# A change to a kernel

A Trainium2 kernel in Tile. Each change is traced through the code before it is run; then its result is given, and at the end why.

## The inputs

From the reference program:

~~~python
D_MODEL = 1024
BATCH = 1
SEQ = 1024
DEPTH = 1
RET_HEADS = 4
RET_DK = 128
RET_DV = 256
RET_CHUNK = 128
NSA_HEADS = 8
NSA_KV_GROUPS = 2
NSA_GROUP_HEADS = NSA_HEADS // NSA_KV_GROUPS
NSA_DK = 64
CMP_BLOCK = 32
CMP_STRIDE = 16
CMP_HIDDEN = 256
SEL_BLOCK = 64
SEL_TOPK = 8
WINDOW = 512
D_FF = 2816
CONV_W = 3
EPS = 1e-6
NEG = -1e30
FORCE = 1e9
IN_SIZES = (RET_HEADS * RET_DK, RET_HEADS * RET_DK, RET_HEADS * RET_DV, RET_HEADS * RET_DV,
            NSA_HEADS * NSA_DK,
            NSA_KV_GROUPS * NSA_DK, NSA_KV_GROUPS * NSA_DK, NSA_KV_GROUPS * NSA_DK,
            NSA_KV_GROUPS * NSA_DK, NSA_KV_GROUPS * NSA_DK, NSA_KV_GROUPS * NSA_DK,
            3 * NSA_HEADS, D_MODEL, D_MODEL)
N_IN = sum(IN_SIZES)
_first_inputs = first_inputs
_narrow_inputs = first_inputs
D_MIX = D_MODEL
D_RWKV = D_MIX // 2
D_S5 = D_MIX - D_RWKV
RWKV_HEAD = 64
N_RWKV_HEADS = D_RWKV // RWKV_HEAD
LORA_W = 64
LORA_A = 64
LORA_G = 128
S5_CH = 16
S5_STATE = 64
def setup_inputs(seed=0):
    out = dict(first_inputs(seed))
    for name, value in second_inputs(seed + 1).items():
        if name != "x":
            out[name + "_2"] = value
    return out
def setup_inputs(seed=0):
    import zlib
    import numpy as np
    out = dict(_drawn_inputs(seed))
    spreads = {}
    factors = {'cmp_b1_v': 3.581,
     'b_ada_2': 8.0,
     'rw_w2_2': 8.0,
     'rw_a0_2': 8.0,
     'rw_a2_2': 4.957,
     'rw_k_k_2': 23.07,
     'rw_k_a_2': 7.902,
     'rw_lnx_w_2': 32.166,
     'rw_lnx_b_2': 200.0,
     's5_a_re_2': 64.0,
     's5_a_im_2': 64.0,
     's5_log_dt_2': 64.0,
     's5_b_re_2': 64.0,
     's5_b_im_2': 64.0,
     's5_c_re_2': 64.0,
     's5_c_im_2': 64.0,
     's5_b_glu_2': 28.746,
     's5_gain_2': 24.631}
    for name, (base, spread) in spreads.items():
        noise = np.random.default_rng([zlib.crc32(name.encode()), seed]).standard_normal(out[name].shape)
        drawn = base * np.exp(spread * noise) if base else spread * noise
        out[name] = __import__('jax').numpy.asarray(drawn.astype(out[name].dtype))
    for name, factor in factors.items():
        out[name] = (out[name] * factor).astype(out[name].dtype)
    return out
~~~

## The kernel

This version passes the check below. Parts that the changes do not touch are left out, as marked.

~~~python
import math
from contextlib import ExitStack
import numpy as np
import concourse.bass as bass
import concourse.tile as tile
from concourse import mybir
F32 = mybir.dt.float32
F32R = mybir.dt.float32r
AF = mybir.ActivationFunctionType
OP = mybir.AluOpType
AX = mybir.AxisListType
PSUM = bass.MemoryType.PSUM
DRAM = bass.MemoryType.DRAM
S = 1024
D = 1024
KT = D // 128
# ... lines 17 to 27 left out
def host_constants():
# ... lines 29 to 46 left out
    late = j > cur[:, :, None]
    c["keep"] = (~(forced | late)).astype(f).reshape(128, 128)
    c["force"] = np.where(late, -FORCE, np.where(forced, FORCE, 0.0)).astype(f).reshape(128, 128)
# ... lines 50 to 79 left out
class Banks:
    def __init__(self, g, cx):
        self.pools = [cx.enter_context(g.pool(f"mb{i}", b, space=PSUM)) for i, b in enumerate((2, 2, 1))]
# ... lines 83 to 94 left out
class Ctx:
    def __init__(self, tc, I, ctx):
        self.tc, self.nc, self.I, self.ctx = tc, tc.nc, I, ctx
# ... lines 98 to 103 left out
        self.W = None
        self.n_ins = 0
        self.WX = None
        self.n_w = 0
        self.more = None
    def pool(self, name, bufs=1, side=None, space=None):
# ... lines 110 to 115 left out
    def alloc(self, name, bufs=1, side=None):
        kw = {} if side is None else {"side": side}
        return self.tc.alloc_tile_pool(name=name, bufs=bufs, reuse_waits="tile", **kw)
    def fill(self, pool, at=0):
# ... lines 120 to 127 left out
    def params(self, key, items):
        nc = self.nc
        rows = [(lab, math.prod(ap.shape) // 128) for lab, ap in items]
        n = sum(r for _, r in rows)
        cols = self.C.tile([128, n], F32, name="pc_" + key)
        with self.pool("pr") as pool:
            raw = pool.tile([n, 128], F32, name="raw_" + key)
            r0 = 0
            out = {}
            for (lab, r), (_, ap) in zip(rows, items):
                nc.sync.dma_start(raw[r0:r0 + r], ap)
# ... lines 139 to 141 left out
            self.transpose(ps[:, :n], raw)
            nc.vector.tensor_copy(cols, ps[:, :n])
        return out
    def transpose(self, out, x):
        n = x.shape[0]
        return self.nc.tensor.transpose(out, x, self.ident[:n, :n])
    def wload(self, srcs, kt=KT, pool=None):
        nc = self.nc
        W = pool or self.W
        m = KT if pool is None else kt
# ... lines 152 to 154 left out
        raw = (self.WX if third else W).tile([128, m, 128], F32, name="wraw", bufs=1 if third else nb)
        hi = W.tile([128, m, 128], F32R, name="whi", bufs=nb)
        lo = W.tile([128, m, 128], F32R, name="wlo", bufs=nb)
        c = 0
        for src in srcs if isinstance(srcs, (list, tuple)) else [srcs]:
            n = src.shape[1]
            nc.sync.dma_start(raw[:, :kt, c:c + n], src.rearrange("(k p) n -> p k n", p=128))
            c += n
        nc.scalar.activation(hi[:, :kt], raw[:, :kt], AF.Copy)
        nc.gpsimd.tensor_sub(lo[:, :kt], raw[:, :kt], hi[:, :kt].bitcast(F32))
        return hi, lo
    def wload2(self, srcs, pool, kt=KT):
        nc = self.nc
        hi = pool.tile([128, kt, 256], F32R, name="w2hi")
        lo = pool.tile([128, kt, 256], F32R, name="w2lo")
        for e, src in enumerate(srcs):
            raw = self.W.tile([128, KT, 128], F32, name="wraw", bufs=2)
            nc.sync.dma_start(raw[:, :kt], src.rearrange("(k p) n -> p k n", p=128))
            sl = slice(e * 128, (e + 1) * 128)
# ... lines 174 to 181 stand in the diff
        i = 0
        last = 3 * kt - 1
        for x, y in ((0, 0), (1, 0), (0, 1)):
# ... lines 185 to 196 stand in the diff
        hi = pool.tile(list(src.shape), F32R, name=name + "_h")
        lo = pool.tile(list(src.shape), F32R, name=name + "_l")
        nc.scalar.activation(hi, src, AF.Copy)
        (eng or nc.vector).tensor_sub(lo, src, hi.bitcast(F32))
        return hi, lo
    def evac(self, t, out, ps):
        return (self.nc.vector.tensor_copy if t else self.nc.scalar.copy)(out, ps)
    def square_sum(self, acc, x, first, tp, scale=1.0):
        nc = self.nc
        if first:
            nc.scalar.activation(acc, x, AF.Square, scale=scale)
        else:
            sq = tp.tile([128, 512], F32, name="nsq", tag="ct", bufs=2)
            nc.scalar.activation(sq, x, AF.Square, scale=scale)
            nc.vector.tensor_add(acc, acc, sq)
    def token_sums(self, accs, bank):
        ss = bank()
        out = []
        for j, acc in enumerate(accs):
            for i in range(4):
                self.nc.tensor.matmul(ss[:, 4 * j + i:4 * j + i + 1], acc[:, i * 128:(i + 1) * 128], self.ones[:, 0:1], start=True, stop=True)
            out.append(ss[:, 4 * j:4 * j + 4])
        return out
    def rsqrt(self, r, x, scale, eps):
        nc = self.nc
        nc.vector.tensor_scalar(r, x, scale, eps, op0=OP.mult, op1=OP.add)
        nc.scalar.activation(r, r, AF.Sqrt)
        nc.vector.reciprocal(r, r)
    def products(self):
        ins = self.nc.cur_bb.bb.instructions
# ... lines 227 to 232 stand in the diff
    def bank_pn(self):
        return self.PN.tile([128, 512], F32, name="pn")
    def over_partitions(self, r, bank):
        rb = bank()
        for i in range(4):
            self.transpose(rb[:, i * 128:(i + 1) * 128], r[:, i:i + 1].to_broadcast([128, 128]))
        return rb
    def rstd(self, xs, tp, eps, bank):
        acc = tp.tile([128, 512], F32, name="nacc", bufs=1)
        for k, x in enumerate(xs):
            self.square_sum(acc, x, k == 0, tp)
        ss, = self.token_sums([acc], bank)
        r = self.small()
        self.rsqrt(r, ss, 1.0 / (128 * len(xs)), eps)
        return self.over_partitions(r, bank)
    def scaled(self, get, rb, gain, out, tp=None, shift=None, split=lambda x: x, order=lambda x: x):
        nc = self.nc
        for k in range(KT):
# ... lines 251 to 258 left out
            else:
                nc.scalar.activation(hi, h, AF.Identity, bias=shift[:, k:k + 1], scale=1.0)
                nc.vector.scalar_tensor_tensor(lo, h, shift[:, k:k + 1], hi.bitcast(F32), op0=OP.add, op1=OP.subtract)
    def stream(self, src, hf, pool, bufs=3):
        def get(k):
            t = pool.tile([128, 512], F32, name="st", bufs=bufs)
# ... lines 265 to 267 left out
def side_by_side(tc, groups, fill, m, lag, slack, loose=(), more=0):
    parts = []
    for x in groups:
        ps = [[]]
# ... lines 272 to 279 left out
    for p in range(len(c0)):
        n0 = sum(len(x) for x in c0[:p])
        order += [(n0 + k, y) for k, y in enumerate(c0[p])]
        order += [(n0 + k + lag + 0.5, y) for k, y in enumerate(c1[p])]
        n0 -= len(c0[p - 1]) if p else 0
        order += [(n0 + PRE0 + PRE1 * k + 0.25 if p else -9 + k, y) for k, y in enumerate(pre[p])]
    order.sort(key=lambda x: x[0])
    no_sync = mybir.DependencyInfo(mybir.DependencyClass.NoSync, mybir.DependencyReason.DATA)
    j = 0.0
    for pos, y in order:
# ... lines 290 to 293 left out
        for f in fill[a:b]:
            tc.add_manual_dep(f, y[-1].name, no_sync, reason="side by side")
        e = a - 1 - slack
        if e >= 0 and not any(l <= a < l + 60 for l in loose):
            for i in y:
                tc.add_manual_dep(i, fill[e].name, no_sync, reason="side by side")
# ... lines 300 to 303 left out
class Nsa:
# ... lines 305 to 318 left out
    def cmp_proj(self, tp):
        g = self.g
        self.kc2 = [tp.tile([128, 2, 512], F32, name=f"kc2{i}") for i in range(2)]
        for kv, c in ((0, C_KCR), (1, C_VCR)):
            def ev(t, ps, kv=kv):
                for gr in range(2):
                    r = slice(gr * 64, gr * 64 + 64)
                    for o in range(2):
                        g.evac(o, self.kc2[kv][o * 64:o * 64 + 64, gr, t * 256:(t + 1) * 256], ps[r, o::2])
            g.proj(self.w_in[:, c:c + 128], self.a, ev)
    def values_gates(self, tp):
        g, nc, w_in = self.g, self.g.nc, self.w_in
        w = [tp.tile([128, KT, 280], F32R, name=f"vw{x}") for x in "hl"]
        for c0, c, n in ((0, C_VS, 128), (128, C_VW, 128), (256, C_NG, 24)):
            raw = g.W.tile([128, KT, 128], F32, name="wraw", bufs=2)[:, :, :n]
            nc.sync.dma_start(raw, w_in[:, c:c + n].rearrange("(k p) n -> p k n", p=128))
            hi, lo = (z[:, :, c0:c0 + n] for z in w)
            nc.scalar.activation(hi, raw, AF.Copy)
            nc.gpsimd.tensor_sub(lo, raw, hi.bitcast(F32))
# ... lines 338 to 344 left out
                v1 = g.st.tile([128, 512], F32, name="st").rearrange("p (i b c) -> p i b c", i=4, b=2)
# ... lines 346 to 356 left out
    def compress(self, tp):
        g, nc, I, par = self.g, self.g.nc, self.g.I, self.par
        for kv, nm in ((0, "k"), (1, "v")):
            w1 = tp.tile([128, 16, 256], F32, name="cw1")
            w2 = g.st.tile([128, 512], F32, name="st")[:, :128].rearrange("p (j n) -> p j n", j=2)
            nc.sync.dma_start(w1, I["cmp_w1_" + nm][0].rearrange("(l p) n -> p l n", p=128))
            nc.sync.dma_start(w2, I["cmp_w2_" + nm][0].rearrange("(j p) n -> p j n", p=128))
            im = tp.tile([128, 16, 126], F32, name="cim")
            pos, b1 = par["pos_" + nm], par["b1_" + nm]
# ... lines 366 to 370 left out
            for j in range(2):
# ... lines 372 to 374 left out
                nc.scalar.activation(hid[:, j], ps, AF.Gelu_apprx_tanh, bias=b1[:, j:j + 1], scale=1.0)
            c32 = g.st.tile([128, 512], F32, name="st")[:64, :128].rearrange("p (j n) -> p j n", j=2)
# ... lines 377 to 396 left out
    def group_proj(self, gr):
# ... lines 398 to 402 left out
        def ev(t, ps):
# ... lines 404 to 412 left out
        g.proj(pair(C_KS, C_KW), a, ev)
        for j in range(2):
            def ev(t, ps, j=j):
                sl = slice(t * 512, (t + 1) * 512)
                for e in range(2):
# ... lines 418 to 422 left out
                    nc.scalar.activation(q[r, sl], ps[r], AF.Copy, scale=sc)
# ... lines 424 to 428 left out
                v = g.st.tile([128, 512], F32, name="st").rearrange("p (i c) -> p i c", i=4)
# ... lines 430 to 432 left out
        g, nc, tp, ap = self.g, self.g.nc, self.tp, self.ap
# ... lines 434 to 468 left out
        g, nc, tp = self.g, self.g.nc, self.tp
        sb = [tp.tile([128, S if b == 0 else 640], F32, name=f"s{b}", bufs=5 - (b == 0)) for _ in range(4)]
        st = tp.tile([128, 3, 4], F32, name="ast")
# ... lines 472 to 492 left out
        g, nc, tp = self.g, self.g.nc, self.tp
        for kt in range(n // 128):
# ... lines 495 to 507 left out
        g, nc, tp = self.g, self.g.nc, self.tp
# ... lines 509 to 548 left out
def gate_out(g, a, w_in, c, dst, n):
    def ev(t, ps):
        o = g.st.tile([128, 512], F32, name="st")
# ... lines 552 to 556 left out
    tp, p1, p2, p3 = P["tp"], P["p1"], P["p2"], P["p3"]
# ... lines 558 to 561 left out
    for e, (nm, c) in enumerate((("rq", C_RQ), ("rk", C_RK))):
# ... lines 563 to 574 left out
        ps = g.PM.tile([128, 512], F32, name="mm")
# ... lines 576 to 580 left out
        pk = p1.tile([128, 4, 128], F32, name="r1")
# ... lines 582 to 585 left out
        pi = p1.tile([128, 4, 128], F32, name="r1")
# ... lines 587 to 596 left out
        ps = p2.tile([128, 256], F32, name="r2")
# ... lines 598 to 625 left out
            pt = p1.tile([128, 4, 128], F32, name="r1")
# ... lines 627 to 630 left out
def retention(g, a, w_in, gn_g, D_, yp, side_job, rest, early):
    with ExitStack() as cx:
        P = {n: cx.enter_context(g.pool("r" + n)) for n in ("vp", "tp")}
# ... lines 634 to 658 left out
def merge(g, D_, I, yn):
# ... lines 660 to 662 left out
    M = [([], []) for _ in range(2)]
    yb = [[], []]
    with g.pool("gt") as gp, g.pool("mgr") as rp:
        yr = load_split(g, rp, D_["yr"], KT, "yr")
        for n in range(KT):
            def ev(t, ps):
# ... lines 669 to 672 left out
            g.proj(I["w_nsa_o"][0][:, n * 128:(n + 1) * 128], yn, ev, kt=4)
        for n in range(KT):
            def ev(t, ps):
# ... lines 676 to 681 left out
                M[t][0].append(hi)
                M[t][1].append(lo)
            g.proj(I["w_ret_o"][0][:, n * 128:(n + 1) * 128], yr, ev)
    return M, Mp
def out1(g, D_, M, hf, acc, tp, bank, into=None):
    nc = g.nc
    sl = slice(hf * 512, (hf + 1) * 512)
    with g.pool("ox", side="right") as xp:
# ... lines 690 to 694 left out
        for n in range(KT):
            def ev(_, ps):
                px = bank()
                for i in range(4):
                    g.transpose(px[:, i * 128:(i + 1) * 128], xs[i][:, n * 128:(n + 1) * 128])
                x = into[n] if into else g.st.tile([128, 512], F32, name="st")
# ... lines 701 to 704 left out
                g.square_sum(acc, x, n == 0, tp)
            g.proj(g.I["w_out"][0][:, n * 128:(n + 1) * 128], M[hf], ev, nt=1)
# ... lines 707 to 714 left out
def first_norm(g, gain, a):
    nc = g.nc
    with g.pool("xl", 8) as lp, g.pool("xs", 2) as tp, g.pool("xlp", 4, space=PSUM) as pp:
        tiles = []
# ... lines 719 to 724 left out
        for i, x in enumerate(tiles):
# ... lines 726 to 730 left out
            if i % 4 == 3:
                sl = slice((i - 3) * 128, (i + 1) * 128)
                for k in range(KT):
# ... lines 734 to 737 left out
                    nc.scalar.activation(hi, ps, AF.Copy, scale=gain[:, k:k + 1])
# ... lines 739 to 743 left out
def merged(x, y):
    out = []
    for z in (x, y):
        n = sum(w for w, _ in z)
# ... lines 748 to 751 left out
    return [z[1:] for z in sorted(out, key=lambda z: z[0])]
def skewed(x):
    t, p = x[0::2], x[1::2]
    out = t[:SKEW]
    for k, y in enumerate(p):
        out += t[k + SKEW:k + SKEW + 1] + [y]
    return out
def beside_attention(tc, parts, fill):
    order = list(parts[0][0])
    for j, (_, s, w, v) in enumerate(parts):
        order += merged(s, skewed(w))
        order += merged(skewed(v), parts[j + 1][0]) if j + 1 < len(parts) else skewed(v)
    total = sum(w for w, _ in order)
    no_sync = mybir.DependencyInfo(mybir.DependencyClass.NoSync, mybir.DependencyReason.DATA)
    n = len(fill) - HEAD
    c, done = 0.0, HEAD
    for w, y in order:
        c += w
        to = HEAD + int(n * c / total)
        if y:
            for f in fill[done:to]:
                tc.add_manual_dep(f, y[-1].name, no_sync, reason="beside the attention")
            done = to
def nsa_phase(g, par, D_):
    I = g.I
    w_in, gab = I["w_in"][0], D_["gab"]
    hp = g.alloc("hp", side="right")
    a = tuple([hp.tile([128, S], F32R, name=f"h{x}{k}") for k in range(KT)] for x in "hl")
    g.st = g.alloc("st", 3)
    g.W = g.alloc("W")
# ... lines 782 to 786 left out
    fill = [(24 + 2 * h + e, c + 128 * h) for h in range(EARLY) for e, c in enumerate((C_RQ, C_RK))]
    fill += [(n, cols[n]) for n in [*range(8), *range(16, 24), *range(8, 16)]]
    with ExitStack() as cx:
# ... lines 790 to 795 left out
        N.tp = cx.enter_context(g.pool("at", 2))
        for n, b in (("pct", 1), ("pth", 2), ("ptl", 2)):
            N.tp.tile([128, 512], F32R, name=n, bufs=b)
        for gr in range(2):
# ... lines 800 to 805 left out
            beside_attention(g.tc, parts, g.products())
    return a, hp, lambda: [gate_out(g, a, w_in, c, gab, n) for n, c in fill[sum(CUT):]]
def block1(g, par, D_, side_job):
    I = g.I
    a, hp, rest = nsa_phase(g, par, D_)
    with g.pool("mgy") as yp:
        r, yn = retention(g, a, I["w_in"][0], par["gn_g"], D_, yp, side_job, rest, EARLY)
        hp.release()
        m = merge(g, D_, I, yn)
    g.WX = g.alloc("WX")
# ... lines 816 to 824 left out
    t = pool.tile([128, 514], F32, name="at", bufs=2)
    I = g.I
# ... lines 827 to 831 left out
def s5_prep(g, I, T, bank, raw):
    nc, tc = g.nc, g.tc
    V, P = nc.vector, nc.gpsimd
    with ExitStack() as cx:
        tp = cx.enter_context(g.pool("s5p", 1, side="right"))
# ... lines 837 to 842 stand in the diff
        A = tp.tile([128, 2, 16], F32, name="s_A")
        V.tensor_copy(A, ps[:, 0:32].rearrange("p (r q) -> p r q", r=2))
        ar, ai = A[:, 0], A[:, 1]
        dt = small("dt")
        for b in range(2):
# ... lines 848 to 854 left out
        V.tensor_scalar(n, n, MAGIC, None, op0=OP.subtract)
# ... lines 856 to 859 left out
        V.tensor_scalar(h, r, 0.5, None, op0=OP.mult)
# ... lines 861 to 866 left out
        V.scalar_tensor_tensor(sn, sn, 1.0, h, op0=OP.add, op1=OP.mult)
        V.tensor_scalar(cs, cs, 1.0, None, op0=OP.add)
        ur, ui, cm = (small(k) for k in ("ur", "ui", "cm"))
        V.scalar_tensor_tensor(ui, sn, 2.0, cs, op0=OP.mult, op1=OP.mult)
        V.scalar_tensor_tensor(cm, sn, -2.0, sn, op0=OP.mult, op1=OP.mult)
        V.tensor_scalar(ur, cm, 1.0, None, op0=OP.add)
# ... lines 873 to 890 left out
        def cmul(E1, E2, o_re, o_im, a, b, shape, nm):
            m = [bp.tile([128, 640], F32, name=f"s_m{i}") for i in range(4)]
# ... lines 893 to 906 left out
        V.memset(PW[:, 1, :, 0], 0.0)
        V.tensor_copy(PW[:, 0, :, 1], br)
        V.tensor_copy(PW[:, 1, :, 1], bi)
        for k in range(2, 5):
            cmul(V, V, PW[:, 0, :, k], PW[:, 1, :, k], (PW[:, 0, :, k - 1], PW[:, 1, :, k - 1]), (br, bi), (16,), "pw")
# ... lines 912 to 920 stand in the diff
        V.tensor_scalar(BB[:, 2], BB[:, 1], -1.0, None, op0=OP.mult)
        ba = [bp.tile([128, 16, 4, 16], F32, name=f"s_ba{i}", tag=f"s_big{i}") for i in range(2)]
        for q in range(2):
            hs = slice(q * 8, q * 8 + 8)
            w4 = lambda z: z[:, hs, :, None].to_broadcast([128, 8, 4, 16])
# ... lines 926 to 928 left out
        st = bp.tile([128, 4, 128], F32, name="s_st")
        yield
        V.memset(st, 0.0)
        for a4 in range(4):
            for ri in range(2):
                ps = bank()
                for k in range(4):
                    g.transpose(ps[0:64, k * 128:(k + 1) * 128], ba[ri][:, a4 * 4 + k].rearrange("p s c -> p (s c)"))
                for b in range(2):
                    r = slice(b * 64, b * 64 + 64)
                    g.evac(b, st[r, :, r], ps[0:64].rearrange("p (a q) -> p a q", a=4)[:, :, r])
                nc.sync.dma_start(binv[:, a4 * 4:a4 * 4 + 4, ri], st)
# ... lines 941 to 956 stand in the diff
            hs = slice(q * 8, q * 8 + 8)
            w9 = lambda z: z[:, hs, :, None].to_broadcast([128, 8, 5, 16])
            c9 = lambda z: z[:, hs, None, :].to_broadcast([128, 8, 5, 16])
            cmul(V, V, ca[0][:, hs], ca[1][:, hs], (w9(PW[:, 0]), w9(PW[:, 1])), (c9(CC[:, 0]), c9(CC[:, 1])), (8, 5, 16), "ca")
        yield
# ... lines 962 to 966 left out
        K = bp.tile([128, 16, 2, 4, 16], F32, name="s_K")
        V.memset(K, 0.0)
        for b in range(2):
            H = bp.tile([16, 16, 4, 16], F32, name="s_H")
            rr = slice(b * 64, (b + 1) * 64)
            for q in range(2):
                ps = bank()
# ... lines 974 to 985 left out
        Cd = bp.tile([128, 16, 2, 4, 16], F32, name="s_K")
        V.memset(Cd, 0.0)
        for ri, nm in enumerate(("car", "cai")):
            for b in range(2):
                V.tensor_copy(Cd[b * 64:(b + 1) * 64, :, b], ca[ri][b * 64:(b + 1) * 64, :, 1:5])
            nc.sync.dma_start(T[nm], Cd.rearrange("p a b s c -> p (a b s c)"))
        yield
        for _ in range(2):
            V.tensor_mul(mag, mag, mag)
            cmul(V, V, ur, ui, (ur, ui), (ur, ui), (16,), "u")
        E = [bp.tile([128, 16, 129], F32, name=f"s_E{i}") for i in range(2)]
# ... lines 997 to 1012 left out
        rho = bp.tile([128, 16, 129], F32, name="s_rho")
# ... lines 1014 to 1017 left out
def s5_main(g, U, T, par, carry, first, dst, bank):
    nc, I = g.nc, g.I
    V, P = nc.vector, nc.gpsimd
    with ExitStack() as cx:
        zp = cx.enter_context(g.pool("s5z", side="right"))
        zz = zp.tile([128, 4, 512], F32, name="zz")
        with g.pool("s5t", 1, side="right") as tb, g.pool("s5w", 1, side="right") as wk:
            for q in range(4):
# ... lines 1026 to 1030 left out
                ps = bank()
                for a in range(4):
                    g.transpose(ps[:, a * 128:(a + 1) * 128], U[:, q * 4 + a])
# ... lines 1034 to 1036 left out
                pr = [bank(), bank()]
                for ri in range(2):
                    for a in range(4):
                        nc.tensor.matmul(pr[ri][:, a * 128:(a + 1) * 128], bn[:, a, ri], uT[:, a], start=True, stop=True)
# ... lines 1041 to 1049 left out
                for ri in range(2):
                    if first:
                        P.memset(Z[ri][:, :, 0:1], 0.0)
                    else:
                        P.tensor_copy(Z[ri][:, :, 0:1], carry[:, ri, q * 4:q * 4 + 4, None])
# ... lines 1055 to 1078 left out
                ps = bank()
# ... lines 1080 to 1091 left out
        for n in range(4):
            ps = bank()
            for s in range(4):
                g.transpose(ps[:, s * 128:(s + 1) * 128], zz[:, s, n * 128:(n + 1) * 128])
            g.evac(n % 2, zT[n], ps)
# ... lines 1097 to 1099 left out
        for n in range(4):
            w = g.wload(I["s5_w_glu_2"][0][:, n * 128:(n + 1) * 128], 4, gw)
            ps = bank()
            g.mm3(ps, w, hl, 0, 4)
            nc.scalar.activation(o5[n], ps, AF.Sigmoid, bias=par["b_glu"][:, n:n + 1], scale=1.0)
            V.tensor_mul(o5[n], o5[n], zT[n])
        rb = g.rstd(o5, zq, EPS, bank)
# ... lines 1107 to 1115 left out
def rwkv_half(g, hf, zd, I, par, Sc, dst, banks, groups):
    nc, tc = g.nc, g.tc
    V, P, A = nc.vector, nc.gpsimd, nc.scalar
    with ExitStack() as cx:
        tp = cx.enter_context(g.pool("wt", 1, side="right"))
# ... lines 1121 to 1136 left out
        def unit_pair(p, hb, AR, kk, k1, bp_, kp, zvs, PP, bon, Sp):
            def bank():
                groups[hb].append(g.products())
                return banks.chain(hb)
            g.products()
# ... lines 1142 to 1144 left out
            pg = [bank(), bank()]
            for h in range(2):
                for u in range(2):
                    for n, src in enumerate((kk, k1)):
# ... lines 1149 to 1167 left out
            for u in range(2):
                tk = slice(t0 + u * 128, t0 + (u + 1) * 128)
                ps = bank()
                for n, src in enumerate((bp_, kp, zvs)):
                    g.transpose(ps[:, n * 128:(n + 1) * 128], src[:, tk])
                ps = ps[:, 0:384].rearrange("p (n k) -> p n k", n=3)
                A.copy(TM[0:64, u, 0:3], ps[0:64])
                A.copy(TM[64:128, u, 1], ps[64:128, 0])
                A.copy(TM[64:128, u, 0:4:3], ps[64:128, 1:3])
            for l in range(5):
# ... lines 1178 to 1181 left out
                px = bank()
# ... lines 1183 to 1188 left out
                pt = bank()
# ... lines 1190 to 1197 left out
            for u in range(2):
                for c in range(2):
                    n = 4 * hb + 2 * u + c
                    r, o = rows[c], rows[1 - c]
                    px, pz = bank(), bank()
# ... lines 1203 to 1207 left out
                    groups[hb].append(g.products())
                    RS = G[r, :, u, 0, a_[c]]
                    A.copy(RS, px[r, 0:128].rearrange("p (h k) -> p h k", h=2))
                    for h in range(2):
                        nc.tensor.matmul(pz[r, h * 64:h * 64 + 64], TT[r, u, h], RS[:, h], start=True, stop=True)
                    groups[hb].append(g.products())
# ... lines 1214 to 1222 left out
                    A.copy(yv[o, u], px[o, 0:128].rearrange("p (h k) -> p h k", h=2))
# ... lines 1224 to 1231 left out
            A.activation(rs, rs, AF.Sqrt)
# ... lines 1233 to 1236 left out
            pt = bank()
# ... lines 1238 to 1240 left out
            for c in range(2):
                A.activation(t1.rearrange("p (i c t) -> p i c t", c=2, t=64)[:, :, c],
                             pt[:, 0:256].rearrange("p (i c t) -> p i c t", c=2, t=64)[:, :, 1 - c],
                             AF.Identity, bias=par["lnx_b"][:, p:p + 1], scale=par["lnx_w"][:, p:p + 1])
            P.tensor_tensor(t1, t1, bon[:, t0:t0 + 256], op=OP.add)
            pg = bank()
            nc.tensor.matmul(pg[:, 0:256], lg2[:, p * 128:(p + 1) * 128], z13[:, t0:t0 + 256], start=True, stop=True)
            V.tensor_tensor(t1, t1, pg[:, 0:256], op=OP.mult)
            groups[hb].append(g.products())
            return t1
        def bank():
            groups[2].append(g.products())
            return banks.side()
# ... lines 1254 to 1258 left out
        A.activation(z12[0:64], z12[0:64], AF.Tanh)
        A.activation(z13, z13, AF.Sigmoid)
        g.products()
        for p in range(4):
# ... lines 1263 to 1269 left out
            ps = bank()
            nc.tensor.matmul(ps, lw2[0:64, fs], z12[0:64], start=True, stop=True)
            sw = tp.tile([128, 512], F32, name="sw", tag="sw")
            A.activation(sw, ps, AF.Sigmoid, bias=par["w0"][:, p:p + 1], scale=1.0)
            ps = bank()
            nc.tensor.matmul(ps, lw2[64:128, fs], z12[64:128], start=True, stop=True)
            aa = tp.tile([128, 512], F32, name="aa")
            A.activation(aa, ps, AF.Sigmoid, bias=par["a0"][:, p:p + 1], scale=1.0)
# ... lines 1278 to 1280 left out
            for ex, sc in ((PP, -EM), (PI, EM)):
                V.memset(ex[:, :, 0:1], 0.0)
                A.activation(ex[:, :, 1:65], sw3, AF.Exp, scale=sc)
# ... lines 1284 to 1288 left out
            A.activation(sq, kk, AF.Square)
# ... lines 1290 to 1295 left out
            ps = bank()
            nc.tensor.matmul(ps, bones, rk, start=True, stop=True)
            V.tensor_tensor(bon, zv, ps, op=OP.mult)
            ps = bank()
# ... lines 1300 to 1303 left out
            A.activation(rn, rn, AF.Sqrt)
            V.reciprocal(rn, rn)
            A.copy(sq.rearrange("p (n k) -> p n k", k=64), rn[:, :, None].to_broadcast([128, 8, 64]))
            ps = bank()
# ... lines 1308 to 1321 left out
            bp_ = tp.tile([128, 512], F32, name="bp", tag="sq")
# ... lines 1323 to 1333 left out
            groups[2].append(g.products())
# ... lines 1335 to 1340 left out
class Ffn:
    def __init__(self, g, D_, par):
        self.g, self.D, self.par = g, D_, par
        self.A = g.alloc("FA")
        self.P = P = g.alloc("F")
        self.h = tuple([P.tile([128, 512], F32R, name=f"f{x}{k}") for k in range(KT)] for x in "hl")
        self.x = [P.tile([128, 512], F32, name=f"fx{k}") for k in range(KT)]
        small = P.tile([128, 128], F32, name="carry")
        self.carry = small[:, 0:44].rearrange("p (f c) -> p f c", c=2)
        self.zc, self.s5c = small[:, 44:58], small[:, 64:96].rearrange("p (a b) -> p a b", a=2)
        self.Sc = P.tile([128, 4, 2, 64], F32, name="Sc")
# ... lines 1352 to 1357 stand in the diff
        g = self.g
        ss, = g.token_sums([acc], g.bank_pn)
        self.r[key] = g.small()
        g.rsqrt(self.r[key], ss, 1.0 / D, EPS)
    def norm(self, kind, hf):
        g = self.g
        rb = g.over_partitions(self.r[kind, hf], g.bank_pn)
        gain, shift = (self.par["norm_ffn"], None) if kind == 1 else (self.ad["sc_f"], self.ad["sh_f"])
        if hf:
            g.scaled(g.stream(self.D["x1" if kind == 1 else "x4"], hf, g.st), rb, gain, self.h, shift=shift)
        else:
            g.scaled(lambda k: self.x[k], rb, gain, self.h, self.P, shift)
    def conv_gelu(self, hf, f):
        g, nc, P = self.g, self.g.nc, self.P
        cw, cb = self.par["conv_w"], self.par["conv_b"]
        at = P.tile([128, 514], F32, name="at", bufs=2)
# ... lines 1374 to 1377 left out
        g.proj(g.I["w_up"][0][:, f * 128:(f + 1) * 128], self.h, lambda t, ps: nc.scalar.copy(at[:, 2:], ps), nt=1)
# ... lines 1379 to 1386 left out
    def up(self, kind, hf, f, j, last):
        g, nc, P, I = self.g, self.g.nc, self.P, self.g.I
# ... lines 1389 to 1391 left out
        else:
            c = P.tile([128, 512], F32, name="ct", bufs=2)
            g.proj(I["ffn_w_gate_2"][0][:, f * 128:(f + 1) * 128], self.h, lambda t, ps: nc.scalar.activation(c, ps, AF.Silu), nt=1)
            w = I["ffn_w_up_2"][0][:, f * 128:(f + 1) * 128]
        hi = self.A.tile([128, 512], F32R, name=f"ah{j}")
        lo = self.A.tile([128, 512], F32R, name=f"al{j}")
        def ev(t, ps):
            nc.vector.tensor_tensor(c, c, ps, op=OP.mult)
            nc.scalar.activation(hi, c, AF.Copy)
            (nc.vector if last else nc.gpsimd).tensor_sub(lo, c, hi.bitcast(F32))
        g.proj(w, self.h, ev, nt=1)
        return hi, lo
    def down(self, kind, hf, f0, nf, n, A):
        g, nc, I, P = self.g, self.g.nc, self.g.I, self.P
        wd = (I["w_down"] if kind == 1 else I["ffn_w_down_2"])[0]
# ... lines 1407 to 1412 stand in the diff
            else:
                nc.vector.scalar_tensor_tensor(x, ps, self.ad["g_f"][:, n:n + 1], x, op0=OP.mult, op1=OP.add)
            if f0 + nf == NF:
# ... lines 1416 to 1423 stand in the diff
            for j in range(nf):
                hi, lo = self.up(kind, hf, f0 + j, j, j == nf - 1)
                A[0].append(hi)
                A[1].append(lo)
                yield
            if f0 + nf == NF:
                self.accs = [self.acc(n) for n in ("nacc", "nacc2")[:3 - kind]]
            for n in range(KT):
                self.down(kind, hf, f0, nf, n, A)
                yield
    def to_block2(self, hf, hp=None):
        g, nc = self.g, self.g.nc
        m1, m2 = g.token_sums(self.accs, g.bank_pn)
        r1, r2, q = g.small(), g.small(), g.small()
        g.rsqrt(r1, m1, 1.0 / D, EPS)
        nc.vector.tensor_mul(q, r1, r1)
        nc.vector.tensor_mul(q, q, m2)
        g.rsqrt(r2, q, 1.0 / D, EPS)
        nc.vector.tensor_mul(r2, r2, r1)
        gs = g.small((128, KT))
        nc.vector.tensor_mul(gs, self.par["norm_final"], self.ad["sc_m"])
        a = self.h if hp is None else tuple([hp.tile([128, 512], F32R, name=f"m{x}{k}") for k in range(KT)] for x in "hl")
        g.scaled(lambda k: self.x[k], g.over_partitions(r2, g.bank_pn), gs, a, self.P, self.ad["sh_m"], by_chunk, by_step)
        return a, r1
    def x3(self, hf, r1):
        g, nc = self.g, self.g.nc
        rb = g.over_partitions(r1, g.bank_pn)
        for k in range(KT):
            x = self.x[k]
            nc.vector.scalar_tensor_tensor(x, x, self.par["norm_final"][:, k:k + 1], rb, op0=OP.mult, op1=OP.mult)
            nc.sync.dma_start(self.D["x3"][k * 128:(k + 1) * 128, hf * 512:(hf + 1) * 512], x)
            yield
    def to_tokens(self, x, n):
# ... lines 1457 to 1466 stand in the diff
        self.rstd_of(self.accs[0], (3, hf))
        r = self.r[3, hf]
        for i in range(4):
            o = self.o[:, i]
            if i % 2:
                nc.vector.tensor_scalar(o, o, r[:, i:i + 1], None, op0=OP.mult)
            else:
                nc.scalar.activation(o, o, AF.Copy, scale=r[:, i:i + 1])
            nc.sync.dma_start(dst[hf * 512 + i * 128:hf * 512 + (i + 1) * 128, :], o)
def by_chunk(x):
    return x.rearrange("p (j s) -> p j s", s=4)
def by_step(x):
    return x.rearrange("p (s j) -> p j s", s=4)
class Mixer:
# ... lines 1481 to 1487 stand in the diff
            for m in range(2):
                if m:
# ... lines 1490 to 1495 stand in the diff
                    for b in range(2):
# ... lines 1497 to 1502 stand in the diff
        tp = self.F.P
        for n in range(14):
            zr = tp.tile([128, 514], F32, name="at", bufs=2)[:, 1:]
            if hf == 0:
                nc.gpsimd.memset(zr[:, 0:1], 0.0)
            else:
                nc.gpsimd.tensor_copy(zr[:, 0:1], self.zc[:, n:n + 1])
            g.proj(w[:, n * 128:(n + 1) * 128], a, lambda t, ps: nc.scalar.copy(by_chunk(zr[:, 1:]), by_step(ps)), nt=1)
# ... lines 1511 to 1514 left out
            with g.tc.issue_after(mark.ins):
                next(beside, None)
            nc.vector.scalar_tensor_tensor(d, d, self.par["mu"][:, n:n + 1], zr[:, 1:], op0=OP.mult, op1=OP.add)
            nc.sync.dma_start(self.D["zd"][n * 128:(n + 1) * 128, hf * 512:(hf + 1) * 512], d)
    def mix(self, hf, U, T):
        ts = slice(hf * 512, (hf + 1) * 512)
        s5_main(self.g, U.rearrange("p a b s c -> p a (b s c)"), T, self.par, self.s5c, hf == 0, self.D["mix"][512:1024, ts], self.banks.any)
# ... lines 1522 to 1524 left out
    def out(self, hf, acc):
        g, nc = self.g, self.g.nc
        ts = slice(hf * 512, (hf + 1) * 512)
        with g.pool("mo", side="right") as mp:
            get = g.stream(self.D["mix"], hf, g.st)
            M = ([], [])
            for k in range(KT):
                hi, lo = g.split(mp, f"mo{k}", get(k))
                M[0].append(hi)
                M[1].append(lo)
            get = g.stream(self.D["x3"], hf, g.st)
            for n in range(KT):
                def ev(t, ps):
                    x = get(n) if hf else self.F.x[n]
                    if not hf:
                        nc.sync.dma_start(x, self.D["x3"][n * 128:(n + 1) * 128, ts])
                    nc.vector.scalar_tensor_tensor(x, ps, self.ad["g_m"][:, n:n + 1], x, op0=OP.mult, op1=OP.add)
                    if hf:
                        nc.sync.dma_start(self.D["x4"][n * 128:(n + 1) * 128, ts], x)
                    g.square_sum(acc, x, n == 0, self.F.P)
                g.proj(g.I["w_out_2"][0][:, n * 128:(n + 1) * 128], M, ev, nt=1)
# ... lines 1546 to 1548 left out
FREE = (16, 15)
def second_part(g, D_, par, par2, ad, merged, dst):
    m, mp = merged
    F = Ffn(g, D_, par)
    F.ad, F.fin = ad, par2["fin"]
    cx = ExitStack()
    banks = Banks(g, cx)
    F.bank = banks.any
    M = Mixer(g, D_, F, par2, ad, banks)
    T = s5_tables(g)
    def take(it, n=999):
        for _ in range(n):
            if next(it, it) is it:
                return
    def u_tile():
        up = g.alloc("U", side="right")
        return up, up.tile([128, 16, 2, 4, 16], F32, name="U")
    def out2(hf):
        acc = F.acc("nacc2")
        M.out(hf, acc)
        F.rstd_of(acc, (2, hf))
    g.more = banks
    raw = s5_raw(g, F.P)
    acc = F.acc()
    take(out1(g, D_, m, 0, acc, F.P, banks.any, F.x))
    F.rstd_of(acc, (1, 0))
    acc = F.acc()
    o1 = out1(g, D_, m, 1, acc, F.P, banks.any)
    take(o1, 2)
    F.norm(1, 0)
    take(o1)
    F.rstd_of(acc, (1, 1))
    mp.release()
# ... lines 1582 to 1590 stand in the diff
    f11 = F.steps(1, 1)
# ... lines 1592 to 1608 stand in the diff
    n = len(fill)
    a, r1 = F.to_block2(1)
    g.products()
    x3 = F.x3(1, r1)
    M.z_proj(1, a, x3)
# ... lines 1614 to 1624 stand in the diff
        g.products()
        take(f20, 54 - FREE[1])
# ... lines 1627 to 1634 stand in the diff
        F.finish(0, dst)
        take(f21)
        F.finish(1, dst)
    cx.close()
    F.P.release()
    F.A.release()
def ada(g, par, I, tp):
# ... lines 1642 to 1646 left out
    for m in range(12):
        acc = tp.tile([128, 512], F32, name="ada_a")
        for k in range(KT):
            raw = tp.tile([128, 512], F32, name="ada_w", bufs=2)
            nc.sync.dma_start(raw, w[k * 128:(k + 1) * 128, m * 512:(m + 1) * 512])
            if k:
                nc.vector.scalar_tensor_tensor(acc, raw, sc[:, k:k + 1], acc, op0=OP.mult, op1=OP.add)
            else:
                nc.vector.tensor_scalar(acc, raw, sc[:, 0:1], None, op0=OP.mult)
        ps = g.PN.tile([128, 512], F32, name="pn")
        for j in range(4):
            nc.tensor.matmul(ps[:, j:j + 1], acc[:, j * 128:(j + 1) * 128], g.ones[:, 0:1], start=True, stop=True)
# ... lines 1659 to 1662 left out
    r = {n: out[:, i * 8:(i + 1) * 8] for i, n in enumerate(("sh_m", "sc_m", "g_m", "sh_f", "sc_f", "g_f"))}
    r["all"] = out
    return r
def params2(g, I):
    par = g.params("c", [("b_ada", col(I["b_ada_2"][0])), ("c", col(I["c_2"][0])), ("fin", col(I["final_gain_2"])),
# ... lines 1668 to 1671 left out
def build(tc, I, dst):
    with ExitStack() as ctx:
# ... lines 1674 to 1677 left out
        D_ = {n: g.DR.tile([r, S], F32, name="d_" + n) for n, r in
              (("yn", 512), ("gab", 3 * D + 256 * EARLY), ("yr", D), ("x1", D), ("x3", D), ("x4", D), ("zd", 1792), ("mix", D))}
# ... lines 1680 to 1690 left out
_INS = ['x', 'norm_mix', 'w_in', 'ret_gn_g', 'cmp_pos_k', 'cmp_w1_k', 'cmp_b1_k', 'cmp_w2_k', 'cmp_pos_v', 'cmp_w1_v',
# ... lines 1692 to 1694 left out
        's5_log_dt_2', 's5_b_re_2', 's5_b_im_2', 's5_c_re_2', 's5_c_im_2', 's5_d_2', 's5_w_glu_2', 's5_b_glu_2',
# ... lines 1696 to 1700 left out
    arrays, I = {}, {}
# ... lines 1702 to 1706 left out
        I[name] = nc.dram_tensor("in_" + name, a.shape, mybir.dt.from_np(a.dtype), kind="ExternalInput").ap()
# ... lines 1708 to 1712 left out
~~~

## The check

Each version is built for the chip and then run in the instruction-level simulator with its race detector on. The run must end, and the outputs must be finite and agree with the reference within bounds. A version can fail by a data race, a semaphore race, a deadlock, NaN or inf, wrong values, a read of memory that it has not written, or a refusal by the build. The simulator fills memory that was never written with NaN and refuses most reads of bytes that still belong to an earlier tile. Tile gives a tile its slot at its first write; tiles of one tag take their slots in the order in which the code first writes them, while other ready work may be reordered; a deadlock over slots is found when the kernel is built. The race detector takes semaphore waits and drains, with what follows from them, as order. Queue order serves between TensorE's matmuls and transposes, except in the row-tile case below; on another engine it does not order a compute instruction's write after an earlier compute instruction's read, whatever the distance. It also counts as data races, when nothing orders them, two engines on one PSUM bank and 32-partition quadrant, reads included; two matmuls from different row tiles of one tiling mode into one bank and quadrant; and two Pool instructions in which different Q7 cores both read or both write the same 16 partitions, the cores being counted from each operand's start partition. A wait on an engine's compute instruction covers its earlier compute instructions. Most reads of SBUF or PSUM bytes last written under another tensor's name are refused, padding included.

## Change 1, to the kernel above

~~~diff
--- before.py
+++ after.py
@@ -174,8 +174,10 @@
             nc.scalar.activation(hi[:, :, sl], raw[:, :kt], AF.Copy)
             nc.gpsimd.tensor_sub(lo[:, :, sl], raw[:, :kt], hi[:, :, sl].bitcast(F32))
         return hi, lo
-    def mm3(self, ps, w, a, t, kt=KT):
+    def mm3(self, ps, w, a, t, kt=KT, late=False):
         terms = [(k, 0, y) for k in range(kt) for y in range(2)] + [(k, 1, 0) for k in range(kt)]
+        if late:
+            terms.sort(key=lambda x: x[0] == kt - 1)
         for i, (k, x, y) in enumerate(terms):
             self.nc.tensor.matmul(ps, w[x][:, k], a[y][k][:, t * 512:(t + 1) * 512], start=i == 0, stop=i == 3 * kt - 1)
     def mm3t(self, ps, w, a, sl, kt=KT):
@@ -185,12 +187,12 @@
             for k in range(kt):
                 self.nc.tensor.matmul(ps, a[x][k][:, sl], w[y][:, k], start=i == 0, stop=i == last)
                 i += 1
-    def proj(self, srcs, a, evac, kt=KT, nt=2, pool=None):
+    def proj(self, srcs, a, evac, kt=KT, nt=2, pool=None, late=False):
         w = self.wload(srcs, kt, pool)
         pm = lambda: self.PM.tile([128, 512], F32, name="mm")
         for t in range(nt):
             ps = self.more.dense(pm) if self.more else pm()
-            self.mm3(ps, w, a, t, kt)
+            self.mm3(ps, w, a, t, kt, late)
             evac(t, ps)
     def split(self, pool, name, src, eng=None):
         nc = self.nc
@@ -227,6 +229,10 @@
         out = [i for i in ins[self.n_ins:] if i.engine == mybir.EngineType.PE]
         self.n_ins = len(ins)
         return out
+    def hold(self, ins, last):
+        no_sync = mybir.DependencyInfo(mybir.DependencyClass.NoSync, mybir.DependencyReason.DATA)
+        for i in ins:
+            self.tc.add_manual_dep(i, last.name, no_sync, reason="held back")
     def small(self, shape=(128, 4)):
         self.n_small = getattr(self, "n_small", 0) + 1
         return self.C.tile(list(shape), F32, name=f"sm{self.n_small}")
@@ -837,6 +843,12 @@
         bp = cx.enter_context(g.pool("s5b", 1, side="right"))
         def small(n):
             return tp.tile([128, 16], F32, name="s_" + n)
+        B = tp.tile([128, 2, 16, 16], F32, name="s_B")
+        for i, nm in enumerate(("s5_b_re_2", "s5_b_im_2")):
+            nc.sync.dma_start(B[:, i], I[nm][0].rearrange("(a b) p c -> (b p) a c", b=2))
+        craw = tp.tile([128, 2, 4, 64], F32, name="s_craw")
+        for ri, nm in enumerate(("s5_c_re_2", "s5_c_im_2")):
+            nc.sync.dma_start(craw[:, ri], I[nm][0].rearrange("(t g) c p -> (g c) t p", g=8))
         are_im, ldt = raw
         ps = bank()
         g.transpose(ps[:, 0:32], are_im)
@@ -912,9 +924,6 @@
         PR = tp.tile([128, 2, 16, 4], F32, name="s_PR")
         for s in range(4):
             V.tensor_copy(PR[:, :, :, s], PW[:, :, :, 3 - s])
-        B = tp.tile([128, 2, 16, 16], F32, name="s_B")
-        for i, nm in enumerate(("s5_b_re_2", "s5_b_im_2")):
-            nc.sync.dma_start(B[:, i], I[nm][0].rearrange("(a b) p c -> (b p) a c", b=2))
         BB = tp.tile([128, 3, 16, 16], F32, name="s_BB")
         bc = lambda z: z[:, :, None].to_broadcast([128, 16, 16])
         cmul(V, V, BB[:, 0], BB[:, 1], (bc(cr), bc(ci)), (B[:, 0], B[:, 1]), (16, 16), "bb")
@@ -941,16 +950,12 @@
             yield
         yield
         CC = tp.tile([128, 2, 16, 16], F32, name="s_CC")
-        for ri, nm in enumerate(("s5_c_re_2", "s5_c_im_2")):
-            cv = I[nm][0].rearrange("(t g) c p -> t (g c) p", g=8)
+        for ri in range(2):
+            ps = bank()
             for t in range(4):
-                raw = bp.tile([128, 64], F32, name="s_craw")
-                nc.sync.dma_start(raw, cv[t])
-                ps = bank()
-                g.transpose(ps[0:64, 0:128], raw)
-                for b in range(2):
-                    V.tensor_copy(CC[b * 64:(b + 1) * 64, ri, t * 4:t * 4 + 4],
-                                  ps[0:64, 0:128].rearrange("p (a b c) -> p a b c", b=2, c=16)[:, :, b])
+                g.transpose(ps[0:64, t * 128:(t + 1) * 128], craw[:, ri, t])
+            for b in range(2):
+                V.tensor_copy(CC[b * 64:(b + 1) * 64, ri], ps[0:64].rearrange("p (a b c) -> p a b c", b=2, c=16)[:, :, b])
         yield
         ca = [bp.tile([128, 16, 5, 16], F32, name=f"s_ca{i}") for i in range(2)]
         for q in range(2):
@@ -1352,6 +1357,7 @@
         for n, b in (("nacc", 1), ("nacc2", 1), ("ct", 2)):
             P.tile([128, 512], F32, name=n, tag=n, bufs=b)
         self.r = {}
+        self.tokens = None
     def acc(self, name="nacc"):
         return self.P.tile([128, 512], F32, name=name)
     def rstd_of(self, acc, key):
@@ -1407,6 +1413,8 @@
         x = self.x[n]
         if f0 == 0 and hf:
             nc.sync.dma_start(x, self.D["x1" if kind == 1 else "x4"][n * 128:(n + 1) * 128, hf * 512:(hf + 1) * 512])
+        before = self.tokens
+        self.tokens = None
         def ev(t, ps):
             if kind == 1:
                 nc.vector.tensor_add(x, x, ps)
@@ -1416,8 +1424,15 @@
                 for i, acc in enumerate(self.accs):
                     g.square_sum(acc, x, n == 0, P, self.par["norm_final"][:, n:n + 1] if i else 1.0)
                 if kind == 2:
-                    self.to_tokens(x, n)
-        g.proj(wd[f0 * 128:(f0 + nf) * 128, n * 128:(n + 1) * 128], A, ev, kt=nf, nt=1)
+                    scale = (nc.vector if hf else nc.gpsimd).tensor_scalar
+                    scale(x, x, self.fin[:, n:n + 1], 1.0, op0=OP.mult, op1=OP.mult)
+                    self.tokens = lambda: self.to_tokens(x, n)
+        g.proj(wd[f0 * 128:(f0 + nf) * 128, n * 128:(n + 1) * 128], A, ev, kt=nf, nt=1, late=n == 0)
+        if before:
+            before()
+        if self.tokens and n == KT - 1:
+            self.tokens()
+            self.tokens = None
     def steps(self, kind, hf):
         for f0, nf in CHUNKS:
             A = ([], [])
@@ -1457,10 +1472,11 @@
         g, nc = self.g, self.g.nc
         if n == 0:
             self.o = self.yo.tile([128, 4, D], F32, name="yo", bufs=2)
-        nc.gpsimd.tensor_scalar(x, x, self.fin[:, n:n + 1], 1.0, op0=OP.mult, op1=OP.mult)
         ps = self.bank()
-        for i in range(4):
-            g.transpose(ps[:, i * 128:(i + 1) * 128], x[:, i * 128:(i + 1) * 128])
+        last = [i for i in nc.cur_bb.bb.instructions[-60:] if i.engine == mybir.EngineType.PE][-1]
+        t = [g.transpose(ps[:, i * 128:(i + 1) * 128], x[:, i * 128:(i + 1) * 128]).ins for i in range(4)]
+        if n < KT - 1:
+            g.hold(t, last)
         g.evac(n % 2, self.o[:, :, n * 128:(n + 1) * 128], ps.rearrange("p (i c) -> p i c", i=4))
     def finish(self, hf, dst):
         nc = self.g.nc
@@ -1481,7 +1497,7 @@
     def __init__(self, g, D_, F, par, ad, banks):
         self.g, self.D, self.F, self.par, self.ad, self.banks = g, D_, F, par, ad, banks
         self.zc, self.s5c, self.Sc = F.zc, F.s5c, F.Sc
-    def u_proj(self, a, U, beside, between=lambda: None):
+    def u_proj(self, a, U, between=lambda: None):
         g = self.g
         w = g.I["w_in_2"][0]
         with g.pool("uw", side="right") as wp:
@@ -1490,6 +1506,8 @@
                     between()
                 c0 = 1792 + m * 256
                 wv = g.wload2([w[:, c0:c0 + 128], w[:, c0 + 128:c0 + 256]], wp)
+                if not m:
+                    a, beside = a()
                 for s in range(4):
                     ps = g.PM.tile([128, 512], F32, name="mm")
                     g.mm3t(ps[:, :256], wv, a, slice(s * 128, (s + 1) * 128))
@@ -1497,6 +1515,7 @@
                         mark = g.evac(b, U[:, m * 8:(m + 1) * 8, b, s], ps[:, :256].rearrange("p (a b c) -> p a b c", b=2, c=16)[:, :, b])
                     with g.tc.issue_after(mark.ins):
                         next(beside, None)
+        return a, beside
     def z_proj(self, hf, a, beside):
         g, nc = self.g, self.g.nc
         w = g.I["w_in_2"][0]
@@ -1582,9 +1601,13 @@
     f10 = F.steps(1, 0)
     prep = s5_prep(g, g.I, T, banks.any, raw)
     take(prep, 1)
-    for _ in range(54):
+    for i in range(54):
+        g.products()
         take(f10, 1)
-        take(prep, 1)
+        last = g.products()[-1]
+        if i % 2:
+            take(prep, 1)
+            g.hold(g.products(), last)
     take(prep)
     take(f10)
     F.norm(1, 1)
@@ -1592,17 +1615,18 @@
     up, U = u_tile()
     hp = g.alloc("mh", side="right")
     take(f11, 1)
-    a, r1 = F.to_block2(0, hp)
-    take(f11, 2)
-    x3 = F.x3(0, r1)
-    M.u_proj(a, U, x3)
+    def block2():
+        a, r1 = F.to_block2(0, hp)
+        take(f11, 3)
+        return a, F.x3(0, r1)
+    a, x3 = M.u_proj(block2, U)
     M.z_proj(0, a, x3)
     hp.release()
     g.more = None
     M.mix(0, U, T)
     up.release()
     M.rwkv(0)
-    take(f11, FREE[0])
+    take(f11, FREE[0] - 1)
     g.products()
     take(f11)
     fill = g.products()
@@ -1614,11 +1638,11 @@
     fill += g.products()
     side_by_side(g.tc, M.groups, fill, PER_GROUP[0], LAG, SLACK, [n], MORE[0])
     up, U = u_tile()
-    M.u_proj(a, U, x3, lambda: out2(0))
+    M.u_proj(lambda: (a, x3), U, lambda: out2(0))
+    F.norm(2, 0)
     M.mix(1, U, T)
     up.release()
     M.rwkv(1)
-    F.norm(2, 0)
     f20 = F.steps(2, 0)
     with g.pool("yo", side="right") as F.yo:
         take(f20, FREE[1])
@@ -1627,8 +1651,17 @@
         fill = g.products()
         side_by_side(g.tc, M.groups, fill, PER_GROUP[1], LAG, SLACK, more=MORE[1])
         g.more = banks
-        out2(1)
+        acc = F.acc("nacc2")
+        M.out(1, acc)
+        g.products()
+        take(f20, 2)
+        behind = g.products()
+        F.rstd_of(acc, (2, 1))
+        g.hold(g.products(), behind[len(behind) // 2])
+        take(f20, 2)
+        behind = g.products()
         F.norm(2, 1)
+        g.hold(g.products(), behind[-1])
         take(f20)
         f21 = F.steps(2, 1)
         take(f21, 4)
~~~

### Trace

1. Hunks in order.
 - `mm3`/`proj`: `late` sorts the matmul terms.
 - `hold`: adds NoSync edges.
 - `s5_prep` top: `s_B` loads move up, and a new `s_craw` [128,2,4,64] in `tp` is loaded by two DMAs.
 - `s5_prep` middle: old `s_B` removed.
 - `s5_prep` CC: four transposes into one bank per `ri`, then two copies.
 - `Ffn.__init__`: `self.tokens = None`.
 - `down`: final scaling moves into `ev`, and `to_tokens` is deferred by one `n`.
 - `to_tokens`: its transposes are held.
 - `u_proj`: `a` becomes a callable, evaluated after the first `wload2`.
 - `second_part`: `prep` advances every second trip and is held; `block2` wraps three f11 steps; `FREE[0] - 1`; `F.norm(2, 0)` goes before `mix(1)` and `rwkv(1)`; the tail interleaves f20 with `rstd_of` and `norm(2, 1)`.

2. `late`. For kt=4 the terms are (0,0,0),(0,0,1)...(3,0,1),(0,1,0)..(3,1,0), 12 in all. The stable sort puts the three with k=3 last. `start=i == 0` and `stop=i == 3 * kt - 1` use the new positions, so i=0 is still the first matmul issued and the only one that clears bits. It is the same set of products and only fp32 addition order differs. Closed.

3. `hold(ins, last)` direction. The existing call `tc.add_manual_dep(f, y[-1].name, ...)` makes the fill follow the group, so the first argument follows the second. In every new call `last` was emitted earlier than `ins`: `g.products()[-1]` before `take(prep, 1)`, `behind[...]` before `rstd_of`, and the PE search before the transposes. All these edges point backward in code order, so program order satisfies them, and no cycle arises from them alone. Empty `g.products()` from a prep step without PE work gives an empty loop.

4. Can `last = g.products()[-1]` be empty in the 54-trip loop? Each f10 step is an `up` or a `down`, each with a `proj`. 22 ups plus 8 downs per chunk gives 54 for four chunks and more for five, so all 54 trips do PE work.

5. `s_craw`. Source "(t g) c p -> (g c) t p" with g=8, c=16: g steps 16*64 = 1024 elements and c steps 64, so they merge into 128 partitions; t has 4 and p 64. The destination `craw[:, ri]` is [128,4,64]. Both `ri` are written before any transpose reads them. The last dimension is contiguous.

6. CC. `g.transpose(ps[0:64, t * 128:(t + 1) * 128], craw[:, ri, t])` takes [128,64] to [64,128]. t=0..3 fill columns 0..511, which is one 2 KiB bank. A transpose that clears bits in this bank harms nothing, because nothing accumulates. The view "p (a b c)" with b=2, c=16 gives a=16. Column t*128+g*16+c has a = 4t + g//2 and b = g%2, matching the old `t * 4:t * 4 + 4` blocks. `CC[b * 64:(b + 1) * 64, ri]` is [64,16,16]. Every byte is written and the values are equal.

7. Space. `s_craw` is 2*4*64*4 = 2048 bytes against 256 removed from `s5b`; the net is +1792 per partition. `s_B` was already in `tp`. The total cannot be formed since many pools are left out; the growth is small.

8. Deferred tokens. n=0: `before` None; `ev` sets the lambda. n=1: `before` is n=0's lambda with its own `x, n` (arguments of that `down` call), run after the n=1 proj. n=4: it runs n=3's. n=7: `before()` runs n=6, then `self.tokens()` runs n=7 and clears. Every column block of `self.o` is written before the generator ends, so `finish` reads complete data. For non-final chunks `tokens` stays None.

9. Could `x[n]` be overwritten before its deferred transpose? The reload is at `f0 == 0 and hf` in f21, which comes after `take(f20)`; `M.out(1)` takes `get(n)`, not `self.F.x[n]`. No. Scaling follows `square_sum` in `ev`, so the sum still sees unscaled x. The Vector or Pool `tensor_scalar` has SBUF operands and a [128,1] fp32 scalar, legal on both.

10. `instructions[-60:]` in `to_tokens`: the proj just emitted its matmuls, followed by a handful of evacuation instructions, so a PE entry is there. No bank is held across the call: `ps` of the proj is evacuated in `ev` before `before()` asks for `self.bank()`.

11. `u_proj` with `block2`. `hp` is allocated before `uw` opens, so the right-side stack stays nested. The `w2hi`/`w2lo` tiles are fully written before `block2` and read after it; their `wraw` slots are read by the split in `wload2`, so f11's own `wload` can rotate them. At m=1 `a` is already the tuple.

12. Does the fourth f11 step reach a `down` that reloads `self.x[0]` before `x3` reads it? Steps are 1 + 3 = 4, formerly 1 + 2 = 3. The first `nf` steps are ups. `CHUNKS` is left out; 22 over four or five chunks averages 4.4 to 5.5, so a first chunk of at least 4 is consistent but not shown. The later count 1+3+15 = 19 equals 1+2+16, so the free and fill split is unchanged.

13. `F.norm(2, 0)` earlier. It needs `self.r[2, 0]`, written by `out2(0)` inside the second `u_proj` at m=1, and `self.x`, written there by `M.out(0)`. It overwrites `self.h`, which is `a` from `to_block2(1)`; its last readers are the matmuls of that `u_proj`, earlier in code and tracked. `mix(1)` and `rwkv(1)` print no write to `h` or `F.x`. `x3(1)` has 8 steps against 14 openings in `z_proj`, so it is spent before `out2(0)`.

14. Could the norm's transposes land in a `groups` list and be made to wait on fill that needs `h`? In `rwkv_half`, `g.products()` after the `Sigmoid` on `z13` discards what came before, and the loop's first `bank()` follows it. A call of `bank()` in lines 1254 to 1258 is not visible. From the printed lines, no cycle.

15. Tail. After the side-by-side step f20 must have at least three steps left, or one of the two `behind` lists is empty and its index (`behind[len(behind) // 2]` or `behind[-1]`) fails. 54 steps were taken. With four chunks none remain; with five (62 steps) exactly the last eight downs remain. The following `take(f20)` and the placement of `F.norm(2, 1)`, which overwrites `h`, fit five chunks: all ups are done at 54. The chunk list itself is left out.

16. On that reading downs 0 and 1 run, then `rstd_of` on `nacc2`; f20 kind 2 uses only `("nacc",)`, so the sum is not disturbed. `norm(2, 1)` streams x4, written by `M.out(1)`, and writes `h`, which downs do not read. No bank is held open across these calls.

17. Weighing. No fault is established. The riskiest new access is the early write of `self.h` by `F.norm(2, 0)`, closed by `M.u_proj(lambda: (a, x3), U, lambda: out2(0))` standing before it as the last reader. What remains open is `CHUNKS` and the space total. A pass is forecast.

Verdict before the run: it passes the check (chance of passing: 82 in 100).

### Result

The version passed the check. It also gave the right result on a Trainium2 chip.

## Why change 1 passed

A near version deadlocked:

~~~text
DeadlockException: Deadlock detected!
Tile s_K_11977 (needed by I-11978, InstMemset from kernel.py::992) is waiting for a slot of tag 's_K' (without tag= or offset=, a tile's tag is its name) of pool 's5b' (bufs=1); all of that tag's slots are held by s_K_11843.
Tile st_13775 (needed by I-13776, InstDMACopy from kernel.py::271) is waiting for a slot of tag 'st' (without tag= or offset=, a tile's tag is its name) of pool 'st' (bufs=3); all of that tag's slots are held by st_13760, st_13765, st_13770.
[cut]
~~~

From that version to this one:

~~~diff
--- before.py
+++ after.py
@@ -1602,13 +1602,11 @@
     prep = s5_prep(g, g.I, T, banks.any, raw)
     take(prep, 1)
-    held = []
-    g.products()
     for i in range(54):
+        g.products()
         take(f10, 1)
         last = g.products()[-1]
         if i % 2:
-            g.hold(held, last)
             take(prep, 1)
-            held = g.products()
+            g.hold(g.products(), last)
     take(prep)
     take(f10)
~~~

The riskiest spot is the spreading of `s5_prep` over the `f10` steps. `last = g.products()[-1]` is a matmul emitted before `take(prep, 1)`, and `g.hold(g.products(), last)` ties only that step's TensorE work behind it. Each such edge points backward in code order, so it closes no cycle with slots that are given in code order.

The near version kept `held = g.products()` from one prep step and called `g.hold(held, last)` on the next odd trip, after two more `f10` steps. Prep instructions then waited for a matmul emitted later.

The message fits this: tile `s_K_11977`, the later of two `s_K` tiles in pool `s5b` with `bufs=1`, waits for the slot of `s_K_11843`; a DMA into `st` waits too, with all three slots held. Likely, held prep work had not yet taken a slot or bank that in code order it takes before the later `f10` matmul, while the work behind it could not release `s_K`. The message is cut, and the full cycle is not named.

The deciding rule comes from comparing the two versions, since the cut message shows only the slot waits and no edge: a NoSync edge must not make an instruction wait for a later one that, through slots given in code order, must itself come after the earlier one. That deadlock gave no program; the passing version also gave the right result on the chip.

The trace in hindsight. The forecast was right. Step 3 decided it: every new `hold` names a `last` emitted before the held instructions. It did not single out the prep loop as the most fragile place, and step 17 ranked the early `self.h` write as riskiest instead. The recount agrees: 22 ups plus 8 downs in each of four chunks is 54, five give 62; `s_craw` adds 2048 - 256 = 1792 bytes; 1+3+15 = 1+2+16 = 19. Steps 12 and 15 rested on the left-out `CHUNKS`, steps 7 and 14 on left-out pools and lines. The pass settles that the space suffices, that `behind` was not empty, which needs more than 54 steps, and that no unseen `bank()` closed a cycle.

To carry over. When a change adds scheduling edges between two interleaved streams that share slots or PSUM banks, check for each edge which instruction was emitted first; one that makes an earlier instruction wait for a later one must be followed through every tag, whatever its `bufs`, and every shared bank.
